# Two-layer trunk: scan and attention mixers, gated FFNs, norms, rotary tables

A Trainium2 kernel in Tile, and a series of changes to it. Each change is traced through the code, then its result is given.

`tile_trunk` builds one list of items from `even`, `ffn`, `odd` and `ffn`, and `drive` traces them in order, calling `prep` and `fetch` for weights ahead of `compute` for each matmul unit. TensorE accumulates in four PSUM pools of two tiles each, VectorE and ScalarE evacuate it, and they and GpSimd normalise and combine in SBUF. The generator `s5_prep` is advanced by `back` between units of the first `ffn`, and it leaves its tables in tags `b`, `cx`, `tt`, `rc` and `rs`. In `odd`, `s5a` runs as four interleaved generators, and tables that are finished with give their tags to the attention tiles through `t5`. Tile derives the waits from the accesses to each tile and gives a slot at a tile's first write, while instructions that are not pinned may be reordered.

## The inputs

The reference program's inputs, by name, type and shape:

~~~text
x: float32 [1, 512, 1024]
positions: int32 [1, 512]
norm_mix: float32 [2, 1024]
ev_w_in: float32 [1, 1024, 5648]
ev_conv_w: float32 [1, 4, 1536]
ev_conv_b: float32 [1, 1536]
ev_dt_bias: float32 [1, 16]
ev_a_log: float32 [1, 16]
ev_d_skip: float32 [1, 16]
ev_gate_norm: float32 [1, 1024]
ev_lambdas: float32 [1, 4, 64]
ev_subln: float32 [1, 128]
ev_w_out: float32 [1, 2048, 1024]
od_w_in: float32 [1, 1024, 1184]
od_lam_re: float32 [1, 32, 64]
od_lam_im: float32 [1, 32, 64]
od_log_step: float32 [1, 32]
od_b_re: float32 [1, 32, 64, 16]
od_b_im: float32 [1, 32, 64, 16]
od_c_re: float32 [1, 32, 16, 64]
od_c_im: float32 [1, 32, 16, 64]
od_d_skip: float32 [1, 512]
od_w_glu: float32 [1, 512, 512]
od_b_glu: float32 [1, 512]
od_q_norm: float32 [1, 384]
od_w_uq: float32 [1, 384, 768]
od_kv_norm: float32 [1, 256]
od_w_ukv: float32 [1, 256, 1024]
od_w_out: float32 [1, 1024, 1024]
norm_ffn: float32 [2, 1024]
ffn_gate: float32 [2, 1024, 2816]
ffn_up: float32 [2, 1024, 2816]
ffn_down: float32 [2, 2816, 1024]
norm_final: float32 [1024]
~~~

## The kernel

This version passes the check below. Parts that the changes do not touch are left out, as marked.

~~~python
import math
from contextlib import ExitStack
import numpy as np
import concourse.bass as bass
import concourse.tile as tile
from concourse import mybir
from concourse._compat import with_exitstack
F32 = mybir.dt.float32
F32R = mybir.dt.float32r
BF16 = mybir.dt.bfloat16
I32 = mybir.dt.int32
AF = mybir.ActivationFunctionType
ALU = mybir.AluOpType
AX = mybir.AxisListType
PSUM = bass.MemoryType.PSUM
P = 128
T = 512
D = 1024
KD = D // P
EPS = 1e-6
PAD, PAD5 = 320, 112
FFN = 2816
NH = FFN // P
MAGIC = 12582912.0
NEG = -1.0e30
LAM_INIT = 0.8 - 0.6 * math.exp(-0.3 * 0)
PAR = {}
# ... lines 28 to 33 left out
NPAR = _off
CST = {}
# ... lines 36 to 39 left out
NCST = _off
# ... lines 41 to 51 left out
    def cols(c0, n=P):
        return np.arange(c0, c0 + n)
    def row(flat, name, mat, c0, ncol, k0=0, nk=8, per=2):
        us = [(mat, k0, nk, cols(c0 + j, min(P, ncol - j))) for j in range(0, ncol, P)]
        for j in range(0, len(us), per):
            c[f"{name}{j}"] = (flat, us[j:j + per])
# ... lines 58 to 79 left out
    def heads(per, h0, nh, c0, n):
        return np.concatenate([cols(per * h + c0, n) for h in range(h0, h0 + nh)])
# ... lines 82 to 91 left out
PARTS = (8, 7, 7)
CHUNKS = _chunks()
CH, WLEN = {}, {}
# ... lines 95 to 98 left out
def _bc(ap, shape, axis):
    return ap.unsqueeze(axis).broadcast_to(shape)
class Trunk:
    def __init__(self, ctx, tc, a, out):
        self.ctx, self.tc, self.nc, self.a, self.out = ctx, tc, tc.nc, a, out
        self.n = 0
    def nm(self, s):
        self.n += 1
        return f"{s}_{self.n}"
    def pool(self, ctx, name, bufs=1, space=None):
        kw = {} if space is None else {"space": space}
        return ctx.enter_context(self.tc.tile_pool(name=name, bufs=bufs, **kw))
    def t(self, pool, shape, tag, dt=F32, bufs=None):
        kw = {} if bufs is None else {"bufs": bufs}
        return pool.tile(shape, dt, tag=tag, name=self.nm(tag), **kw)
    def par(self, name, i=0, n=1):
        o = PAR[name][0] + i
        return self.par_sb[:, o:o + n]
    def cst(self, name):
        o, w = CST[name]
        return self.cst_sb[:, o:o + w]
    def ps(self, tag):
        return self.t(self.pp[tag], [P, T], tag)
    def sm_tile(self):
        return self.ps("tp")
# ... lines 124 to 151 left out
    def units(self, name, n, xs, evac, per=2, tags=("mm",), j0=0):
        return [self.unit(f"{name}{j - j % per}", j % per, xs, (lambda ps, j=j: evac(j + j0, ps)), tags)
                for j in range(n)]
# ... lines 155 to 195 left out
    def later(self, n, *fs):
        for j, f in enumerate(fs):
            self.queue.append([n * (j + 1), f])
# ... lines 199 to 203 left out
    def release(self):
        held, self.held = self.held, None
        for evac, ps in held:
            evac(ps)
    def drive(self, items):
        us = [x for x in items if isinstance(x, dict)]
        nxt = {id(u): v for u, v in zip(us, us[1:])}
        seen = set()
        for u in us:
            if u["keep"] is None or u["keep"] not in seen:
                self.left[u["key"]] = self.left.get(u["key"], 0) + 1
            seen.add(u["keep"])
        self.order = list(self.left)
        self.prep(us[0])
        for x in items:
            if isinstance(x, dict):
                if id(x) in nxt:
                    self.prep(nxt[id(x)])
                self.fetch()
                self.compute(x)
            else:
                x()
        self.flush()
    @staticmethod
    def weave(us, fs):
# ... lines 229 to 234 left out
        return out + fs[k:]
    def stat_add(self, st, src, pool=None, tag="sacc"):
        nc = self.nc
        if st["acc"] is None:
            st["acc"] = self.t(pool or self.stp, [P, T], tag)
            nc.scalar.activation(out=st["acc"], in_=src, func=AF.Square)
        else:
            sq = self.t(self.tmp, [P, T], "sq")
            nc.scalar.activation(out=sq, in_=src, func=AF.Square)
            self.padd(st["acc"], st["acc"], sq)
    def regroup(self, out, src):
        d = self.t(self.dram, [P, T], "regroup", bufs=4)
        self.nc.sync.dma_start(out=d, in_=src)
# ... lines 248 to 250 left out
    def padd(self, out, x, y, op=ALU.add):
        self.nc.gpsimd.tensor_tensor(out=out, in0=x, in1=y, op=op)
    def rsqrt_small(self, ms, w, tag):
# ... lines 254 to 262 left out
        V = nc.vector
# ... lines 264 to 271 left out
        return r
    def rstd_tm(self, acc, n, tag="rs", pre=None, scale=1.0):
        nc = self.nc
        ps = self.sm_tile()
# ... lines 276 to 288 left out
    def rstd_row(self, rtm, dst=None):
# ... lines 290 to 297 left out
        return dst
    def split_x(self, pool, tag, src, g, tags=None):
        nc = self.nc
        th, tl = tags or (tag + "h", tag + "l")
# ... lines 302 to 311 left out
    def norm_in(self, i, st, g):
        self.xn[i] = self.split_x(self.xnp, f"x{i}", self.h[i], self.par(g, i))
        self.stat_add(st, self.h[i])
# ... lines 315 to 317 left out
        def one():
            E["rtm"] = self.rstd_tm(E["st"]["acc"], D)
# ... lines 320 to 326 left out
    def setup(self):
        nc, ctx = self.nc, self.ctx
        cp = self.cp = self.pool(ctx, "const")
        self.stp = self.pool(ctx, "stp")
        pad = self.pool(ctx, "pad")
        self.hp = self.pool(ctx, "hp")
# ... lines 333 to 336 left out
        nc.gpsimd.memset(self.t(pad, [P, PAD], "pad")[:, 0:1], 0.0)
        self.pp = {n: self.pool(ctx, "ps_" + n, b, PSUM) for n, b in (("mm", 2), ("sc", 2), ("tp", 2), ("po", 2))}
        self.n_unit = 0
        self.raws, self.kept, self.left = {}, {}, {}
# ... lines 341 to 353 left out
        self.rowb = self.t(cp, [P, 32], "rowb")
        nc.scalar.dma_start(out=self.rowb, in_=self.a["rowp"].broadcast_to([P, 32]))
        self.sel = self.t(cp, [64, 16], "sel", F32R)
        nc.scalar.copy(out=self.sel, in_=self.cst("sel")[0:64, :])
# ... lines 358 to 371 left out
    def first_squares(self, sq):
        nc = self.nc
        for i in range(KD):
            nc.scalar.activation(out=sq[i], in_=self.h[i], func=AF.Square)
            if i % 2:
                nc.vector.tensor_tensor(out=sq[i], in0=sq[i], in1=sq[i - 1], op=ALU.add)
                if i > 1:
                    nc.vector.tensor_tensor(out=sq[i], in0=sq[i], in1=sq[i - 2], op=ALU.add)
        return {"acc": sq[KD - 1]}
    @staticmethod
    def run(gen):
        for _ in gen:
            pass
    def turns(self, f, ang, tmp, w=T, pool=False):
        v = self.nc.vector
        e = self.nc.gpsimd if pool else v
        hi, lo, g, r = tmp
        v.tensor_copy(out=hi, in_=ang)
        hf = hi.bitcast(F32)
        e.tensor_tensor(out=lo, in0=ang, in1=hf, op=ALU.subtract)
        for n, (src, c) in enumerate(((hf, INV2PI[0]), (lo, INV2PI[0]), (hf, INV2PI[1]))):
            yield
            v.tensor_scalar(out=g, in0=src, scalar1=c, scalar2=None, op0=ALU.mult)
            v.tensor_scalar(out=r, in0=g, scalar1=MAGIC, scalar2=MAGIC, op0=ALU.add, op1=ALU.subtract)
            if n == 0:
                e.tensor_tensor(out=f, in0=g, in1=r, op=ALU.subtract)
            else:
                e.tensor_tensor(out=g, in0=g, in1=r, op=ALU.subtract)
                e.tensor_tensor(out=f, in0=f, in1=g, op=ALU.add)
        yield
        v.scalar_tensor_tensor(out=f, in0=lo, scalar=INV2PI[1], in1=f, op0=ALU.mult, op1=ALU.add)
        v.scalar_tensor_tensor(out=f, in0=ang, scalar=INV2PI[2], in1=f, op0=ALU.mult, op1=ALU.add)
        self.wrap(f, r, pool)
    def wrap(self, f, r, pool=False):
        v = self.nc.vector
        e = self.nc.gpsimd if pool else v
        v.tensor_scalar(out=r, in0=f, scalar1=MAGIC, scalar2=MAGIC, op0=ALU.add, op1=ALU.subtract)
        e.tensor_tensor(out=f, in0=f, in1=r, op=ALU.subtract)
        v.tensor_scalar(out=f, in0=f, scalar1=-0.4999999, scalar2=0.4999999, op0=ALU.max, op1=ALU.min)
    def rope_tables(self, cos, sin, invf, sg, tmp, pool=False):
        nc = self.nc
        posi = tmp[0].bitcast(I32)
        self.tc.keep_in_program_order(nc.scalar.dma_start(out=posi, in_=self.a["positions"].broadcast_to([P, T])))
        ang = tmp[1]
        self.tc.keep_in_program_order(nc.vector.tensor_copy(out=ang, in_=posi))
        nc.vector.tensor_scalar(out=ang, in0=ang, scalar1=invf, scalar2=None, op0=ALU.mult)
        yield from self.turns(cos, ang, tmp[2:5] + [tmp[0]], T, pool)
        yield
        self.sincos(cos, cos, sin, sg, tmp[1])
    def sincos(self, f, cos, sin, sg, tmp):
        nc = self.nc
        nc.scalar.activation(out=sin, in_=f, func=AF.Sin, scale=sg)
        nc.scalar.activation(out=tmp, in_=f, func=AF.Abs)
        nc.scalar.activation(out=cos, in_=tmp, func=AF.Sin, bias=self.halfpi, scale=-2.0 * math.pi)
    def even(self, E):
        nc, a = self.nc, self.a
        V, A, G, PE = nc.vector, nc.scalar, nc.gpsimd, nc.tensor
        ident = self.ident
        xs8 = lambda: self.xn
        ctx = ExitStack()
        sp = ssp = None
        def t2(tag, dt=F32, bufs=None):
            return self.t(sp, [P, T], tag, dt, bufs)
        def sm(tag, w=64, dt=F32, bufs=None):
            return self.t(ssp, [P, w], "s_" + tag, dt, bufs)
        def start():
            nonlocal sp, ssp
            sp, ssp = self.pool(ctx, "ev"), self.pool(ctx, "evs")
            self.load_x()
            self.held = []
# ... lines 442 to 451 left out
        def rope_step():
            next(E["rope"], None)
        def ropes():
            for n in ("cos", "sin"):
                V.tensor_tensor(out=self.rope[n], in0=self.rope[n], in1=E["rbc"], op=ALU.mult)
        def raw_tile():
            return self.t(ssp, [P, T + 4], "qraw", bufs=2)
# ... lines 459 to 558 left out
        def v8(x):
            return x.rearrange("p (h d) -> p h d", h=8)
# ... lines 561 to 631 left out
        def gate_norm():
            E["grt"] = self.rstd_tm(gst["acc"], D, "gs")
        def gate_row():
            E["gbc"] = self.t(self.stp, [P, T], "rbc")
            self.rstd_row(E["grt"], E["gbc"])
        def gate_split(j):
            hi = ("bc0", "bc1", "bc2", "bc3", "hs00", "hs01", "hs02", "hs10")[j]
            ya[j] = self.split_x(sp, "ya", xs[j], self.par("gn", j), (hi, f"xdt{j}"))
        vt, qs, ks = [None] * 8, [None] * 8, [None] * 8
        W = {}
# ... lines 642 to 675 left out
        R = (slice(0, 64), slice(64, 128))
# ... lines 677 to 711 left out
        def scores(hd, qb):
            (qa, q2), (k1, k2) = qs[hd], ks[hd]
            if qb == 3:
                W["ss", hd] = sm("ss", 8, bufs=2)
            ss = W["ss", hd]
            n = (qb + 1) * P
            qsl = slice(qb * P, (qb + 1) * P)
            nm = sm("nmx", 2, bufs=2)
            pp = W["pp", hd, qb] = [t2(((("md1", "xs7"), ("hs12", "pp1")) if hd > 2 else (("md1", "fx0"), ("fx1", "pp1")))[c][qb % 2])
                                    for c in range(2)]
            for c in range(2):
                ps = self.ps("sc")
                PE.matmul(ps[:, :n], lhsT=qa[c][:, qsl], rhs=k1[c][:, :n], start=True, stop=False)
                PE.matmul(ps[:, :n], lhsT=q2[c][:, qsl], rhs=k2[c][:, :n], start=False, stop=True)
                V.tensor_reduce(out=nm[:, c:c + 1], in_=ps[:, :n], axis=AX.X, op=ALU.max, negate=True)
                A.activation(out=pp[c][:, :n], in_=ps[:, :n], func=AF.Exp, bias=nm[:, c:c + 1],
                             accum_out=ss[:, 2 * qb + c:2 * qb + c + 1])
            rr = sm("rr", 1, bufs=2)
            V.reciprocal(out=rr, in_=ss[:, 2 * qb + 1:2 * qb + 2])
            V.scalar_tensor_tensor(out=rr, in0=ss[:, 2 * qb:2 * qb + 1], scalar=E["nlam"], in1=rr, op0=ALU.mult,
                                   op1=ALU.mult)
            V.scalar_tensor_tensor(out=pp[0][:, :n], in0=pp[1][:, :n], scalar=rr, in1=pp[0][:, :n], op0=ALU.mult,
                                   op1=ALU.add)
# ... lines 735 to 788 left out
        def ev_ob(j, ps):
            V.tensor_tensor(out=self.h[j], in0=self.h[j], in1=ps, op=ALU.add)
            self.norm_in(j, st2, "nf0")
        L = lambda f, *x: (lambda: f(*x))
# ... lines 793 to 838 left out
    def ffn(self, l, E, gain, back=None):
        nc, a = self.nc, self.a
        V, A, G = nc.vector, nc.scalar, nc.gpsimd
        ctx = ExitStack()
        xs8 = lambda: self.xn
        F = {}
        st2 = E["st2"] = {"acc": None}
        mt = ("mm", "sc")
        def start():
            F["p"] = self.pool(ctx, f"ff{l}")
            self.norm_done(E)
        def ev_g(j, ps):
            gt = F["gt", j] = self.t(F["p"], [P, T], "gt", bufs=2)
            V.tensor_tensor(out=gt, in0=ps, in1=E["rbc"], op=ALU.mult)
            A.activation(out=gt, in_=gt, func=AF.Silu)
            self.padd(gt, gt, E["rbc"], ALU.mult)
        def ev_u(j, ps):
            gt = F["gt", j]
            V.tensor_tensor(out=gt, in0=ps, in1=gt, op=ALU.mult)
            F["hid"].append(self.split_x(F["p"], f"hid{j}", gt, None))
        items, j0 = [], 0
        for pi, nj in enumerate(PARTS):
            if pi == 0:
                items.append(start)
            items.append(lambda: F.__setitem__("hid", []))
            for j in range(nj):
                items += [self.unit(f"g{l}_{j0 + j}", n, xs8, (lambda ps, j=j, e=e: e(j, ps)), mt)
                          for n, e in enumerate((ev_g, ev_u))]
                if back is not None:
                    items.append(back)
            last = pi == len(PARTS) - 1
            def ev(i, ps, last=last):
                V.tensor_tensor(out=self.h[i], in0=self.h[i], in1=ps, op=ALU.add)
                if last:
                    self.norm_in(i, st2, gain)
            if last and gain == "nfin":
                def du(i, hfs):
                    return self.unit(f"d{l}_{pi}_{i - i % 2}", i % 2, None, None, body=self.last_down(i, hfs, F),
                                     keep=i or None)
                items.append(du(0, (0, 1)))
                for hf in range(2):
                    items += [du(i, (hf,)) for i in range(1, KD)]
                    items.append(lambda hf=hf: self.later(1, lambda: self.finish(hf)))
                continue
            for u in self.units(f"d{l}_{pi}_", KD, lambda: F["hid"], ev, tags=mt):
                items.append(u)
                if back is not None:
                    items.append(back)
            j0 += nj
        items += [self.flush, ctx.close]
        return items
    def last_down(self, i, hfs, F):
        nc = self.nc
        n = 256 * len(hfs)
        def f_(hi, lo):
# ... lines 894 to 896 left out
            h = self.h[i][:, cs]
            nc.vector.tensor_tensor(out=h, in0=h, in1=ps[:, 0:n], op=ALU.add)
            for hf in hfs:
                self.last_norm(i, hf)
        return f_
    def last_norm(self, i, hf):
# ... lines 903 to 907 left out
        if i == KD - 1:
            nc.vector.tensor_tensor(out=sq, in0=h, in1=h, op=ALU.mult)
        else:
            nc.scalar.activation(out=sq, in_=h, func=AF.Square)
# ... lines 912 to 915 left out
        def g_():
            ps = self.sm_tile()
            for b in range(2):
                nc.tensor.transpose(ps[:, b * P:(b + 1) * P], hg[:, b * P:(b + 1) * P], self.ident)
            nc.vector.tensor_copy(out=self.otm[:, 2 * hf:2 * hf + 2, i * P:(i + 1) * P],
                                  in_=ps[:, 0:256].rearrange("p (b f) -> p b f", b=2))
        self.later(1 if i == KD - 1 else 2, g_)
    def finish(self, hf):
# ... lines 924 to 926 left out
        for b in range(2):
            for n, x in enumerate(acc):
                nc.tensor.matmul(ps[:, b:b + 1], lhsT=x[:, b * P:(b + 1) * P], rhs=self.ones[:, 0:1],
                                 start=n == 0, stop=n == len(acc) - 1)
        ms = self.t(self.stp, [P, 2], "rsm")
        nc.vector.tensor_scalar(out=ms, in0=ps[:, 0:2], scalar1=1.0 / D, scalar2=EPS, op0=ALU.mult, op1=ALU.add)
        r = self.rsqrt_small(ms, 2, "rs")
        for b in range(2):
            for n in range(2):
# ... lines 936 to 938 left out
                else:
                    nc.vector.tensor_scalar(out=o, in0=o, scalar1=r[:, b:b + 1], scalar2=None, op0=ALU.mult)
                (nc.scalar if n else nc.sync).dma_start(out=self.out[t:t + P, n * T:(n + 1) * T], in_=o)
    def exp_small(self, pool, x, w, tag):
        V = self.nc.vector
        y = self.t(pool, [P, w], tag + "y")
        n = self.t(pool, [P, w], tag + "n")
        r = self.t(pool, [P, w], tag + "r")
        i = self.t(pool, [P, w], tag + "i", I32)
        V.tensor_scalar(out=y, in0=x, scalar1=-87.3, scalar2=88.3, op0=ALU.max, op1=ALU.min)
        V.tensor_scalar(out=n, in0=y, scalar1=1.0 / math.log(2.0), scalar2=MAGIC, op0=ALU.mult, op1=ALU.add)
        V.tensor_scalar(out=n, in0=n, scalar1=MAGIC, scalar2=None, op0=ALU.subtract)
        V.scalar_tensor_tensor(out=r, in0=n, scalar=-0.693359375, in1=y, op0=ALU.mult, op1=ALU.add)
        V.scalar_tensor_tensor(out=r, in0=n, scalar=2.12194440e-4, in1=r, op0=ALU.mult, op1=ALU.add)
        V.tensor_scalar(out=y, in0=r, scalar1=1.0 / 5040, scalar2=1.0 / 720, op0=ALU.mult, op1=ALU.add)
        for c in (1.0 / 120, 1.0 / 24, 1.0 / 6, 0.5, 1.0, 1.0):
            V.tensor_tensor(out=y, in0=y, in1=r, op=ALU.mult)
            V.tensor_scalar(out=y, in0=y, scalar1=c, scalar2=None, op0=ALU.add)
        V.tensor_scalar(out=n, in0=n, scalar1=127.0, scalar2=None, op0=ALU.add)
        V.tensor_copy(out=i, in_=n)
        V.tensor_scalar(out=i, in0=i, scalar1=23, scalar2=None, op0=ALU.logical_shift_left)
        V.tensor_tensor(out=y, in0=y, in1=i.bitcast(F32), op=ALU.mult)
        return y
    def s5_prep(self, sp, tp):
        nc = self.nc
        V, A, G, PE = nc.vector, nc.scalar, nc.gpsimd, nc.tensor
        S = self.s5 = {}
        nc.gpsimd.memset(self.t(tp, [P, PAD5], "pad5")[:, 0:1], 0.0)
        raw = self.t(tp, [P, 4, 16, 16], "bcraw")
        nc.sync.dma_start(out=raw.rearrange("p a q h -> p (a q h)"), in_=self.a["s5bc"])
        cidx = self.t(tp, [P, P], "cidx")
        nc.sync.dma_start(out=cidx, in_=self.a["cidx"])
        def sm(tag, dt=F32, w=16):
            return self.t(tp, [P, w], "p_" + tag, dt)
        lre, lim = self.par("lre", 0, 16), self.par("lim", 0, 16)
        dl = self.exp_small(tp, self.par("lst", 0, 16), 16, "pe")
        yield
        xr, th = sm("xr"), sm("th")
        V.tensor_tensor(out=xr, in0=lre, in1=dl, op=ALU.mult)
        V.tensor_tensor(out=th, in0=lim, in1=dl, op=ALU.mult)
        yield
        r1 = self.exp_small(tp, xr, 16, "pe")
        f = sm("f")
        yield
        yield from self.turns(f, th, [sm("t0", F32R), sm("t1"), sm("t2"), sm("t3")], 16)
        yield
        f4 = sm("f4")
        V.tensor_scalar(out=f4, in0=f, scalar1=4.0, scalar2=None, op0=ALU.mult)
        self.wrap(f4, sm("t3"))
        f4h, f4l = sm("f4h", F32R), sm("f4l")
        V.tensor_copy(out=f4h, in_=f4)
        V.tensor_tensor(out=f4l, in0=f4, in1=f4h.bitcast(F32), op=ALU.subtract)
        yield
        pw = self.t(tp, [P, 2, 5, 16], "p_pw")
        cs, sn = sm("cs"), sm("sn")
        self.sincos(f, cs, sn, 2.0 * math.pi, sm("t0"))
        V.memset(pw[:, 0, 0, :], 1.0)
        V.memset(pw[:, 1, 0, :], 0.0)
        V.tensor_tensor(out=pw[:, 0, 1, :], in0=r1, in1=cs, op=ALU.mult)
        V.tensor_tensor(out=pw[:, 1, 1, :], in0=r1, in1=sn, op=ALU.mult)
        m1, m2 = sm("m1"), sm("m2")
        def cmul(ore, oim, xre, xim, yre, yim):
            V.tensor_tensor(out=m1, in0=xre, in1=yre, op=ALU.mult)
            V.tensor_tensor(out=m2, in0=xim, in1=yim, op=ALU.mult)
            V.tensor_tensor(out=ore, in0=m1, in1=m2, op=ALU.subtract)
            V.tensor_tensor(out=m1, in0=xre, in1=yim, op=ALU.mult)
            V.tensor_tensor(out=m2, in0=xim, in1=yre, op=ALU.mult)
            V.tensor_tensor(out=oim, in0=m1, in1=m2, op=ALU.add)
        for j in range(2, 5):
            yield
            x, y = (j // 2, j - j // 2)
            cmul(pw[:, 0, j, :], pw[:, 1, j, :], pw[:, 0, x, :], pw[:, 1, x, :], pw[:, 0, y, :], pw[:, 1, y, :])
        r4 = S["r4"] = self.t(self.stp, [P, 16], "s5r4")
        V.tensor_tensor(out=r4, in0=r1, in1=r1, op=ALU.mult)
        V.tensor_tensor(out=r4, in0=r4, in1=r4, op=ALU.mult)
        yield
        am, li, den, co = sm("am"), sm("li"), sm("den"), self.t(tp, [P, 2, 4, 16], "p_co")
        V.tensor_scalar(out=am, in0=pw[:, 0, 1, :], scalar1=-1.0, scalar2=None, op0=ALU.add)
        V.tensor_tensor(out=den, in0=lre, in1=lre, op=ALU.mult)
        V.tensor_tensor(out=li, in0=lim, in1=lim, op=ALU.mult)
        V.tensor_tensor(out=den, in0=den, in1=li, op=ALU.add)
        V.reciprocal(out=den, in_=den)
        V.tensor_scalar(out=li, in0=lim, scalar1=-1.0, scalar2=None, op0=ALU.mult)
        c0r, c0i = sm("c0r"), sm("c0i")
        cmul(c0r, c0i, am, pw[:, 1, 1, :], lre, li)
        V.tensor_tensor(out=co[:, 0, 3, :], in0=c0r, in1=den, op=ALU.mult)
        V.tensor_tensor(out=co[:, 1, 3, :], in0=c0i, in1=den, op=ALU.mult)
        for i in range(3):
            yield
            cmul(co[:, 0, i, :], co[:, 1, i, :], co[:, 0, 3, :], co[:, 1, 3, :], pw[:, 0, 3 - i, :],
                 pw[:, 1, 3 - i, :])
        yield
        S["b"] = [[None] * 4 for _ in range(2)]
        S["cx"] = [[None] * 4 for _ in range(2)]
        S["tt"], S["rc"], S["rs"] = [None] * 4, [None] * 4, [None] * 4
        tmps = [self.t(tp, [P, 4, 16], f"p_x{n}") for n in range(2)]
        def expand(dst, cre, cim, n, src, neg):
            for j in range(n):
                if j == 2:
                    yield
                for ri in range(2):
                    V.tensor_tensor(out=tmps[0], in0=src[0], in1=_bc((cre if ri == 0 else cim)(j), [P, 4, 16], 2),
                                    op=ALU.mult)
                    V.tensor_tensor(out=tmps[1], in0=src[1], in1=_bc((cim if ri == 0 else cre)(j), [P, 4, 16], 2),
                                    op=ALU.mult)
                    for g in range(2):
                        rows = slice(64 * g, 64 * g + 64)
                        o = dst[ri][rows, :, j, 16 * g:16 * g + 16]
                        if ri == 0:
                            V.tensor_tensor(out=o, in0=tmps[0][rows], in1=tmps[1][rows], op=ALU.subtract)
                        elif neg:
                            V.scalar_tensor_tensor(out=o, in0=tmps[0][rows], scalar=-1.0, in1=tmps[1][rows],
                                                   op0=ALU.mult, op1=ALU.subtract)
                        else:
                            V.tensor_tensor(out=o, in0=tmps[0][rows], in1=tmps[1][rows], op=ALU.add)
        for Q in range(4):
            q0 = 4 * Q
            e = [self.t(tp, [P, 4, 4, 32], f"p_e{ri}") for ri in range(2)]
            cx = [self.t(sp, [P, 4, 5, 32], f"cx{ri}{Q}") for ri in range(2)]
            for x in e + cx:
                V.memset(x, 0.0)
            yield from expand(e, lambda j: co[:, 0, j, q0:q0 + 4], lambda j: co[:, 1, j, q0:q0 + 4], 4,
                   [raw[:, 0, q0:q0 + 4, :], raw[:, 1, q0:q0 + 4, :]], False)
            yield
            yield from expand(cx, lambda j: pw[:, 0, j, q0:q0 + 4], lambda j: pw[:, 1, j, q0:q0 + 4], 5,
                   [raw[:, 2, q0:q0 + 4, :], raw[:, 3, q0:q0 + 4, :]], True)
            yield
            for ri in range(2):
                ps = self.sm_tile()
                for q in range(4):
                    PE.transpose(ps[:, q * P:(q + 1) * P], e[ri][:, q].rearrange("p i c -> p (i c)"), self.ident)
                S["b"][ri][Q] = self.t(sp, [P, T], f"b{ri}{Q}")
                A.copy(out=S["b"][ri][Q], in_=ps)
                S["cx"][ri][Q] = cx[ri]
            pk = self.sm_tile()
            for ri in range(2):
                for q in range(4):
                    PE.matmul(pk[32 * q:32 * q + 32, 0:P], lhsT=e[ri][:, q, 3, :],
                              rhs=cx[ri][:, q, 0:4, :].rearrange("p j c -> p (j c)"), start=ri == 0, stop=ri == 1)
            tt = S["tt"][Q] = self.t(sp, [P, 4, P], f"tt{Q}")
            G.memset(tt, 0.0)
            for i in range(4):
                for q in range(4):
                    A.copy(out=tt[32 * i:32 * i + 32, q, 32 * i:P], in_=pk[32 * q:32 * q + 32, 0:P - 32 * i])
            yield
            c_, s_ = self.t(sp, [P, 4, P], f"rc{Q}"), self.t(sp, [P, 4, P], f"rs{Q}")
            ci = _bc(cidx, [P, 4, P], 1)
            V.tensor_tensor(out=s_, in0=_bc(f4h.bitcast(F32)[:, q0:q0 + 4], [P, 4, P], 2), in1=ci, op=ALU.mult)
            V.tensor_scalar(out=c_, in0=s_, scalar1=MAGIC, scalar2=MAGIC, op0=ALU.add, op1=ALU.subtract)
            V.tensor_tensor(out=s_, in0=s_, in1=c_, op=ALU.subtract)
            V.tensor_tensor(out=c_, in0=_bc(f4l[:, q0:q0 + 4], [P, 4, P], 2), in1=ci, op=ALU.mult)
            V.tensor_tensor(out=c_, in0=c_, in1=s_, op=ALU.add)
            self.wrap(c_, s_)
            yield
            rt = self.t(tp, [P, 4, P], "p_rt")
            A.activation(out=s_, in_=c_, func=AF.Sin, scale=2.0 * math.pi)
            A.activation(out=rt, in_=c_, func=AF.Abs)
            A.activation(out=c_, in_=rt, func=AF.Sin, bias=self.halfpi, scale=-2.0 * math.pi)
            S["rc"][Q], S["rs"][Q] = c_, s_
            yield
        self.rope = {n: self.t(self.cp, [P, T], "rope_" + n) for n in ("cos", "sin")}
        b4 = raw.rearrange("p a q h -> p (a q h)")
        tq = [x.rearrange("p a b c -> p (a b c)") for x in e]
        tq += [self.t(tp, [P, 4, P], "p_rt", F32R).rearrange("p a b -> p (a b)"), b4[:, 0:T], b4[:, T:2 * T]]
        yield from self.rope_tables(self.rope["cos"], self.rope["sin"], self.cst("if32"), self.cst("sg32"), tq)
    def odd(self, E):
        nc, a = self.nc, self.a
        V, A, G, PE = nc.vector, nc.scalar, nc.gpsimd, nc.tensor
        ident = self.ident
        xs8 = lambda: self.xn
        ctx = ExitStack()
        sp = None
        def start():
            nonlocal sp
            sp = self.pool(ctx, "od")
            self.dram = self.pool(ctx, "swap", space=bass.MemoryType.DRAM)
            self.norm_done(E)
        def t2(tag, dt=F32, bufs=None, shape=None):
            return self.t(sp, shape or [P, T], tag, dt, bufs)
        def t5(tag, dt=F32):
            return self.t(E["s5p"], [P, T], tag, dt)
        u4, yf = [None] * 4, [None] * 4
# ... lines 1121 to 1123 left out
                            in1=E["rbc"].rearrange("p (c i) -> p i c", i=4), op=ALU.mult)
            u4[Q] = t2(f"u4{Q}", shape=[P, 4, P])
            self.regroup(u4[Q], us)
        def v4(x):
            return x.rearrange("p (q c) -> p q c", q=4)[:, :, 0:P - 1]
        def s5a(Q):
            S = self.s5
            pb = [self.ps("po") for _ in range(2)]
            for ri in range(2):
                for q in range(4):
                    PE.matmul(pb[ri][:, q * P:(q + 1) * P], lhsT=S["b"][ri][Q][:, q * P:(q + 1) * P],
                              rhs=u4[Q][:, q, :], start=True, stop=True)
            c_, s_ = (S[n][Q].rearrange("p q c -> p (q c)") for n in ("rc", "rs"))
            t = [t2(x, F32R if Q == 1 else F32) if Q < 3 else t5(x)
                 for x in (("t0", "t1", "t2", "t3"), ("cq1h", "cq1l", "cq2h", "cq2l"), ("t0", "t1", "t2", "t3"),
                           ("rc0", "rs0", "rc1", "rs1"))[Q]]
            if Q == 1:
                t = [x.bitcast(F32) for x in t]
            V.tensor_tensor(out=t[0], in0=pb[0], in1=c_, op=ALU.mult)
            V.tensor_tensor(out=t[1], in0=pb[1], in1=s_, op=ALU.mult)
            V.tensor_tensor(out=t[2], in0=pb[1], in1=c_, op=ALU.mult)
            V.tensor_tensor(out=t[3], in0=pb[0], in1=s_, op=ALU.mult)
            self.padd(t[0], t[0], t[1])
            self.padd(t[2], t[2], t[3], ALU.subtract)
            yield
            for q in range(4):
                for x in (t[0], t[2]):
                    V.tensor_tensor_scan(x[:, q * P:(q + 1) * P],
                                         S["r4"][:, 4 * Q + q:4 * Q + q + 1].broadcast_to([P, P]),
                                         x[:, q * P:(q + 1) * P], 0.0, op0=ALU.mult, op1=ALU.add)
            yield
            if Q == 1:
                hr, hi = (t5(f"b{ri}0").rearrange("p (q c) -> p q c", q=4) for ri in range(2))
            elif Q == 3:
                hr, hi = (t2(f"t{ri}", shape=[P, 4, P]) for ri in range(2))
            else:
                hr, hi = t2("hr", shape=[P, 4, P]), t2("hi", shape=[P, 4, P])
# ... lines 1161 to 1167 left out
            G.tensor_tensor(out=hi[:, :, 1:P], in0=hi[:, :, 1:P], in1=v4(t[3]), op=ALU.add)
            yield
            ps = self.ps("sc")
            for q in range(4):
                o = ps[:, q * P:(q + 1) * P]
                PE.matmul(o, lhsT=S["tt"][Q][:, q, :], rhs=u4[Q][:, q, :], start=True, stop=False)
                PE.matmul(o, lhsT=S["cx"][0][Q][:, q, 1:5, :].rearrange("p j c -> p (j c)"), rhs=hr[:, q, :],
                          start=False, stop=False)
                PE.matmul(o, lhsT=S["cx"][1][Q][:, q, 1:5, :].rearrange("p j c -> p (j c)"), rhs=hi[:, q, :],
                          start=False, stop=True)
            yy = t2("us", bufs=2)
# ... lines 1179 to 1187 left out
        def ev_c(lst, tag, st_, gain):
            def f_(j, ps):
                lst[j] = self.split_x(sp, f"{tag}{j}", ps, self.par(gain, j))
                if tag == "cq":
                    self.stat_add(st_, ps, sp, "scq")
                else:
                    self.stat_add(st_, ps)
# ... lines 1195 to 1201 left out
        def ev_kr(_, ps):
            x = t2("us", bufs=2)[0:32, :]
            V.tensor_tensor(out=x, in0=ps[0:32, :], in1=E["rbc"][0:32, :], op=ALU.mult)
            E["krot"] = t5("cx10")[0:32, :]
            rot(x, 32, E["krot"])
        def rows_k():
            E["rk"] = self.rstd_tm(sk_["acc"], 256, "rk", E["rtm"])
        def rows_k2():
            E["rkb"] = self.rstd_row(E["rk"], self.t(self.stp, [P, T], "sacc"))
        def rows_q():
            E["rq"] = self.rstd_tm(sq_["acc"], 384, "rq", E["rtm"], 96.0 ** -0.5)
        def rows_q2():
            E["rqb"] = self.rstd_row(E["rq"], t2("scq"))
        vt = [None] * 4
        def values(hi, lo):
            for b in range(4):
                ps = self.ps("sc")
                bs = slice(b * P, (b + 1) * P)
                for k in range(2):
                    PE.matmul(ps, lhsT=ck[k][0][:, bs], rhs=hi[:, k, :], start=k == 0, stop=False)
                    PE.matmul(ps, lhsT=ck[k][1][:, bs], rhs=hi[:, k, :], start=False, stop=False)
                    PE.matmul(ps, lhsT=ck[k][0][:, bs], rhs=lo[:, k, :], start=False, stop=k == 1)
                vt[b] = t5(f"b0{b}")
                A.activation(out=vt[b], in_=ps, func=AF.Identity, scale=E["rk"][:, b:b + 1])
        qr, qk = [None, None], [None] * 4
        def ev_qr(half):
            def f_(ps):
                x = t2("us", bufs=2)
                V.tensor_tensor(out=x, in0=ps, in1=E["rqb"], op=ALU.mult)
                qr[half] = t5(f"tt{2 + half}")
                rot(x, P, qr[half])
            return f_
        def ev_qk(m, n):
            def f_(ps):
                if qk[m] is None:
                    qk[m] = [None, None]
                if m < 2:
                    x = [t5(f"{('b1', 'rc')[n]}{2 * (m % 2) + hh}") for hh in range(2)]
                    for hh in range(2):
                        A.dma_start(out=x[hh][96:100, :], in_=a["cmask"][4 * n:4 * n + 4, :])
                else:
                    x = qk[m - 2][n]
                qk[m][n] = x
                for hh in range(2):
                    rw = slice(64 * hh, 64 * hh + 64)
                    V.tensor_tensor(out=x[hh][0:64, :], in0=ps[rw, :], in1=E[("rqb", "rkb")[n]][rw, :], op=ALU.mult)
                    h4 = (2 * m + hh) % 4
                    src = qr[m // 2][32 * h4:32 * h4 + 32, :] if n == 0 else E["krot"]
                    A.copy(out=x[hh][64:96, :], in_=src)
            return f_
        yd = [None] * 4
        W = {}
        def scores(m, qb):
            n = (qb + 1) * P
            nm, ss, rr = (self.t(self.stp, [P, 2], x, bufs=2) for x in ("nmx", "ssum", "rsum"))
            pp = W["pp", m, qb] = [t5(f"rs{2 * (qb % 2) + hh}") for hh in range(2)]
            for hh in range(2):
                ps = self.ps("sc")
                PE.matmul(ps[:, :n], lhsT=qk[m][0][hh][0:100, qb * P:(qb + 1) * P],
                          rhs=qk[m][1][hh][0:100, :n], start=True, stop=True)
                V.tensor_reduce(out=nm[:, hh:hh + 1], in_=ps[:, :n], axis=AX.X, op=ALU.max, negate=True)
                A.activation(out=pp[hh][:, :n], in_=ps[:, :n], func=AF.Exp, bias=nm[:, hh:hh + 1],
                             accum_out=ss[:, hh:hh + 1])
            V.reciprocal(out=rr, in_=ss)
            V.tensor_scalar(out=pp[0][:, :n], in0=pp[0][:, :n], scalar1=rr[:, 0:1], scalar2=None, op0=ALU.mult)
            A.mul(out=pp[1][:, :n], in_=pp[1][:, :n], mul=rr[:, 1:2])
        def flip(m, qb):
            n = (qb + 1) * P
            pp = W["pp", m, qb]
            pt = W["pt", m, qb] = [t5(f"tt{hh}") if qb % 2 else t2(f"u4{hh}") for hh in range(2)]
            for hh in range(2):
                tp = self.sm_tile()
                for kb in range(qb + 1):
                    PE.transpose(tp[:, kb * P:(kb + 1) * P], pp[hh][:, kb * P:(kb + 1) * P], ident)
                (A.copy if hh else V.tensor_copy)(out=pt[hh][:, :n], in_=tp[:, :n])
        def attend(m, qb):
            if qb == 3:
                W["po", m] = self.ps("po")
            po, pt = W["po", m], W["pt", m, qb]
            for kb in range(qb + 1):
                for hh in range(2):
                    h = 2 * m + hh
                    PE.matmul(po[64 * hh:64 * hh + 64, qb * P:(qb + 1) * P], lhsT=vt[kb][:, 64 * h:64 * h + 64],
                              rhs=pt[hh][:, kb * P:(kb + 1) * P], start=kb == 0, stop=kb == qb)
            if qb:
                return
            hi, lo = (t5(f"cx{n}{3 - m}", F32R) for n in range(2))
            A.copy(out=hi, in_=po)
            V.tensor_tensor(out=lo, in0=po, in1=hi.bitcast(F32), op=ALU.subtract)
            yd[m] = (hi, lo)
        yh, yc = [None] * 4, [None] * 4
        def y_split(Q):
            yh[Q] = self.split_x(self.xnp, f"x{Q}", yf[Q], None)
# ... lines 1295 to 1304 left out
        def ev_oc(j, ps):
            V.tensor_tensor(out=self.h[j], in0=self.h[j], in1=ps, op=ALU.add)
        st2 = E["st2"] = {"acc": None}
        def ev_od(j, ps):
            V.tensor_tensor(out=self.h[j], in0=self.h[j], in1=ps, op=ALU.add)
            self.norm_in(j, st2, "nf1")
        L = lambda f, *x: (lambda *y: f(*x, *y))
# ... lines 1312 to 1316 left out
        ukr = [self.unit("cr", 1, xs8, L(ev_kr, 0))]
        lq, lk = lambda: cq, lambda: ck
        def uqr(half):
            return self.unit(("vq", "qn0")[half], (1, 4)[half], lq, ev_qr(half))
        def uqk(m):
            return [self.unit(f"qn{m - m % 2}", 2 * (m % 2) + n, (lq, lk)[n], ev_qk(m, n)) for n in range(2)]
        uv = self.unit("vq", 0, None, None, body=values)
        gens = {}
        def s5(*Qs):
# ... lines 1326 to 1330 left out
            return f_
        items = [start] + uu[:3] + [s5(0), uu[3], s5(0), uck[0], s5(1, 0), uck[1], lambda: self.later(2, rows_k, rows_k2),
                                    s5(1), ucq[0], s5(1), s5(0), ucq[1], s5(2), ucq[2], s5(2, 1),
                                    lambda: self.later(1, rows_q)]
        qk0, qk1 = uqk(0), uqk(1)
        items += ukr + [s5(3, 2), uv, s5(3, 2), qk0[1], qk1[1], rows_q2, uqr(0), s5(3), qk0[0], s5(3), qk1[0], uqr(1)]
        steps = [(m, qb) for m in range(4) for qb in (3, 2, 1, 0)]
        def stage(n):
# ... lines 1339 to 1346 left out
            return f_
        ug = self.units("gl", 4, lambda: yh, ev_glu, 4)
        uc = self.units("yc", 8, lambda: yc, ev_oc, 4)
        at = [stage(n) for n in range(19)]
        items += [L(y_split, Q) for Q in range(4)] + ug + at[:4]
        items += self.weave(uqk(2), at[4:8])
        items += self.weave(uc[:3] + uqk(3), at[8:12])
        items += self.weave(uc[3:], at[12:])
        items += self.units("yd", 8, lambda: yd, ev_od, 4)
        items += [self.flush, ctx.close]
        return items
@with_exitstack
def tile_trunk(ctx, tc, a, out):
# ... lines 1360 to 1367 left out
    def back():
        next(E2["prep"], None)
    def close_s5t():
        for _ in E2["prep"]:
            pass
        c3.close()
        E2["st"] = E1["st2"]
    def open_fin():
        c2.close()
        k.finp = k.pool(c4, "fin")
        k.otm = k.t(k.finp, [P, 4, D], "otm")
        E3["st"] = E2["st2"]
    items = k.even(E0) + [open_s5] + k.ffn(0, E1, "nm1", back) + [close_s5t]
    items += k.odd(E2) + [open_fin] + k.ffn(1, E3, "nfin")
    k.fin = [[], []]
    k.drive(items)
    c4.close()
def _cols(v):
    return np.ascontiguousarray(np.asarray(v).reshape(-1, P).T)
def pack(i):
    i = {k: np.asarray(v) for k, v in i.items()}
    f = np.float32
    par = np.zeros((P, NPAR), f)
    def put(n, v):
        o, w = PAR[n]
        par[:v.shape[0], o:o + w] = v
    put("nm0", _cols(i["norm_mix"][0]))
    put("nm1", _cols(i["norm_mix"][1]))
    put("nf0", _cols(i["norm_ffn"][0]))
    put("nf1", _cols(i["norm_ffn"][1]))
    put("nfin", _cols(i["norm_final"]))
# ... lines 1399 to 1410 left out
    put("d4", np.tile(i["od_d_skip"][0].reshape(16, 32).T, (4, 1)))
    cst = np.zeros((P, NCST), f)
    def putc(n, v):
        o, w = CST[n]
        cst[:, o:o + w] = v
    r = np.arange(P)
    putc("ident", np.eye(P))
    mask = (r[:, None] <= r[None, :]).astype(f)
    cidx = np.ascontiguousarray(np.broadcast_to(r[None, :], (P, P))).astype(f)
    if64 = (10000.0 ** (-np.arange(32) * (2.0 / 64))).astype(f)
    if32 = (10000.0 ** (-np.arange(16) * (2.0 / 32))).astype(f)
# ... lines 1422 to 1432 left out
    bc = np.concatenate([_t16(i["od_b_re"][0]), _t16(i["od_b_im"][0]),
                         _t16(i["od_c_re"][0].transpose(0, 2, 1)), _t16(i["od_c_im"][0].transpose(0, 2, 1))], axis=1)
    arrays = {"xt": i["x"][0].T, "positions": i["positions"], "par": par, "cst": cst, "mask": mask, "cidx": cidx,
              "rowp": rowp, "s5bc": bc, "cmask": cm}
    mats = {n: i[n][0] for n in ("ev_w_in", "ev_w_out", "od_w_in", "od_w_glu", "od_w_uq", "od_w_ukv", "od_w_out")}
# ... lines 1438 to 1447 left out
def _t16(v):
    return v.reshape(16, P, 16).transpose(1, 0, 2).reshape(P, 256)
def kernel(**inputs):
    import concourse.bacc as _bacc
    import concourse.tile as _tile
    from concourse.bass_utils import run_bass_kernel_spmd as _run
    arrays = pack(inputs)
    nc = _bacc.Bacc("TRN2", target_bir_lowering=False, num_devices=1, dynamic_dma_scratch_size=1024)
    aps, feed = {}, {}
    for n, v in arrays.items():
        feed[f"in_{n}_dram"] = v
        aps[n] = nc.dram_tensor(f"in_{n}_dram", v.shape, mybir.dt.from_np(v.dtype), kind="ExternalInput").ap()
    out = nc.dram_tensor("out_0_dram", (T, D), F32, kind="ExternalOutput").ap()
# ... lines 1461 to 1465 left out
~~~

## The check

Each version is built for the chip and then run in the instruction-level simulator with its race detector on. The run must end, and the outputs must be finite and agree with the reference within bounds. A version can fail by a data race (a PSUM bank conflict among them), a semaphore race, a deadlock, NaN or inf, wrong values, a read of memory that it has not written, or a refusal by the build. The simulator fills memory that was never written with NaN and refuses most reads of bytes that still belong to an earlier tile. Tile gives a tile its slot at its first write; tiles of one tag take their slots in the order in which the code first writes them, while other ready work may be reordered; a deadlock over slots is found when the kernel is built.

## Change 1, to the kernel above

~~~diff
--- before.py
+++ after.py
@@ -411,9 +411,9 @@
     def rope_tables(self, cos, sin, invf, sg, tmp, pool=False):
         nc = self.nc
         posi = tmp[0].bitcast(I32)
-        self.tc.keep_in_program_order(nc.scalar.dma_start(out=posi, in_=self.a["positions"].broadcast_to([P, T])))
+        nc.scalar.dma_start(out=posi, in_=self.a["positions"].broadcast_to([P, T]))
         ang = tmp[1]
-        self.tc.keep_in_program_order(nc.vector.tensor_copy(out=ang, in_=posi))
+        nc.vector.tensor_copy(out=ang, in_=posi)
         nc.vector.tensor_scalar(out=ang, in0=ang, scalar1=invf, scalar2=None, op0=ALU.mult)
         yield from self.turns(cos, ang, tmp[2:5] + [tmp[0]], T, pool)
         yield
@@ -972,16 +972,13 @@
             return self.t(tp, [P, w], "p_" + tag, dt)
         lre, lim = self.par("lre", 0, 16), self.par("lim", 0, 16)
         dl = self.exp_small(tp, self.par("lst", 0, 16), 16, "pe")
-        yield
         xr, th = sm("xr"), sm("th")
         V.tensor_tensor(out=xr, in0=lre, in1=dl, op=ALU.mult)
         V.tensor_tensor(out=th, in0=lim, in1=dl, op=ALU.mult)
         yield
         r1 = self.exp_small(tp, xr, 16, "pe")
         f = sm("f")
-        yield
-        yield from self.turns(f, th, [sm("t0", F32R), sm("t1"), sm("t2"), sm("t3")], 16)
-        yield
+        self.run(self.turns(f, th, [sm("t0", F32R), sm("t1"), sm("t2"), sm("t3")], 16))
         f4 = sm("f4")
         V.tensor_scalar(out=f4, in0=f, scalar1=4.0, scalar2=None, op0=ALU.mult)
         self.wrap(f4, sm("t3"))
@@ -1005,10 +1002,9 @@
             V.tensor_tensor(out=m2, in0=xim, in1=yre, op=ALU.mult)
             V.tensor_tensor(out=oim, in0=m1, in1=m2, op=ALU.add)
         for j in range(2, 5):
-            yield
             x, y = (j // 2, j - j // 2)
             cmul(pw[:, 0, j, :], pw[:, 1, j, :], pw[:, 0, x, :], pw[:, 1, x, :], pw[:, 0, y, :], pw[:, 1, y, :])
-        r4 = S["r4"] = self.t(self.stp, [P, 16], "s5r4")
+        r4 = S["r4"] = self.t(sp, [P, 16], "s5r4")
         V.tensor_tensor(out=r4, in0=r1, in1=r1, op=ALU.mult)
         V.tensor_tensor(out=r4, in0=r4, in1=r4, op=ALU.mult)
         yield
@@ -1024,7 +1020,6 @@
         V.tensor_tensor(out=co[:, 0, 3, :], in0=c0r, in1=den, op=ALU.mult)
         V.tensor_tensor(out=co[:, 1, 3, :], in0=c0i, in1=den, op=ALU.mult)
         for i in range(3):
-            yield
             cmul(co[:, 0, i, :], co[:, 1, i, :], co[:, 0, 3, :], co[:, 1, 3, :], pw[:, 0, 3 - i, :],
                  pw[:, 1, 3 - i, :])
         yield
@@ -1034,9 +1029,8 @@
         tmps = [self.t(tp, [P, 4, 16], f"p_x{n}") for n in range(2)]
         def expand(dst, cre, cim, n, src, neg):
             for j in range(n):
-                if j == 2:
-                    yield
                 for ri in range(2):
+                    x, y = src[ri], src[1 - ri]
                     V.tensor_tensor(out=tmps[0], in0=src[0], in1=_bc((cre if ri == 0 else cim)(j), [P, 4, 16], 2),
                                     op=ALU.mult)
                     V.tensor_tensor(out=tmps[1], in0=src[1], in1=_bc((cim if ri == 0 else cre)(j), [P, 4, 16], 2),
@@ -1057,10 +1051,10 @@
             cx = [self.t(sp, [P, 4, 5, 32], f"cx{ri}{Q}") for ri in range(2)]
             for x in e + cx:
                 V.memset(x, 0.0)
-            yield from expand(e, lambda j: co[:, 0, j, q0:q0 + 4], lambda j: co[:, 1, j, q0:q0 + 4], 4,
+            expand(e, lambda j: co[:, 0, j, q0:q0 + 4], lambda j: co[:, 1, j, q0:q0 + 4], 4,
                    [raw[:, 0, q0:q0 + 4, :], raw[:, 1, q0:q0 + 4, :]], False)
             yield
-            yield from expand(cx, lambda j: pw[:, 0, j, q0:q0 + 4], lambda j: pw[:, 1, j, q0:q0 + 4], 5,
+            expand(cx, lambda j: pw[:, 0, j, q0:q0 + 4], lambda j: pw[:, 1, j, q0:q0 + 4], 5,
                    [raw[:, 2, q0:q0 + 4, :], raw[:, 3, q0:q0 + 4, :]], True)
             yield
             for ri in range(2):
@@ -1136,7 +1130,7 @@
             c_, s_ = (S[n][Q].rearrange("p q c -> p (q c)") for n in ("rc", "rs"))
             t = [t2(x, F32R if Q == 1 else F32) if Q < 3 else t5(x)
                  for x in (("t0", "t1", "t2", "t3"), ("cq1h", "cq1l", "cq2h", "cq2l"), ("t0", "t1", "t2", "t3"),
-                           ("rc0", "rs0", "rc1", "rs1"))[Q]]
+                           ("tt0", "rs0", "tt1", "rs1"))[Q]]
             if Q == 1:
                 t = [x.bitcast(F32) for x in t]
             V.tensor_tensor(out=t[0], in0=pb[0], in1=c_, op=ALU.mult)
@@ -1236,7 +1230,8 @@
                 if qk[m] is None:
                     qk[m] = [None, None]
                 if m < 2:
-                    x = [t5(f"{('b1', 'rc')[n]}{2 * (m % 2) + hh}") for hh in range(2)]
+                    x = [t5((("b10", "b11"), ("rc0", "rc1"), ("b12", "b13"), ("rc2", "rs2"))[2 * m + n][hh])
+                         for hh in range(2)]
                     for hh in range(2):
                         A.dma_start(out=x[hh][96:100, :], in_=a["cmask"][4 * n:4 * n + 4, :])
                 else:
@@ -1254,7 +1249,7 @@
         def scores(m, qb):
             n = (qb + 1) * P
             nm, ss, rr = (self.t(self.stp, [P, 2], x, bufs=2) for x in ("nmx", "ssum", "rsum"))
-            pp = W["pp", m, qb] = [t5(f"rs{2 * (qb % 2) + hh}") for hh in range(2)]
+            pp = W["pp", m, qb] = [t5((("rs0", "rs1"), ("rc3", "rs3"))[qb % 2][hh]) for hh in range(2)]
             for hh in range(2):
                 ps = self.ps("sc")
                 PE.matmul(ps[:, :n], lhsT=qk[m][0][hh][0:100, qb * P:(qb + 1) * P],
@@ -1380,7 +1375,8 @@
     items = k.even(E0) + [open_s5] + k.ffn(0, E1, "nm1", back) + [close_s5t]
     items += k.odd(E2) + [open_fin] + k.ffn(1, E3, "nfin")
     k.fin = [[], []]
-    k.drive(items)
+    with tc.manual_schedule(engines={mybir.EngineType.DVE}):
+        k.drive(items)
     c4.close()
 def _cols(v):
     return np.ascontiguousarray(np.asarray(v).reshape(-1, P).T)
~~~

The change pins only VectorE to program order with `tc.manual_schedule`, drops the two `keep_in_program_order` calls, moves `r4` into `sp`, removes several yields from `s5_prep`, and renames tags in `odd`. Two things are to be checked: whether all readers of the old `tt`, `rc` and `rs` tiles precede their slots' new writers in VectorE's order, and whether the unpinned `posi` load always reaches the pinned `tensor_copy`.

`s5a` has three yields, so four parts, and `items` names each `Q` in four `s5` entries. `S["tt"][0]` and `S["tt"][1]` are last read in part four of `s5a(0)` and `s5a(1)`, the latter at `s5(2, 1)`. The new `tt0`, `rs0`, `tt1`, `rs1` are first written later, at the first `s5(3, 2)`. `ev_qk(0, 1)` takes `rc0`, `rc1` of those two finished generators; `ev_qk(1, 1)` takes `rc2`, `rs2`, and `s5a(2)` ends at the second `s5(3, 2)`, before `qk1[1]`. `scores` takes `rs0`, `rs1`, `rc3`, `rs3` behind the last `s5(3)`. Every old reader comes first.

In `s5_prep`, `tmp[0]` is the last `e[0]`, which already has its slot. The load follows that tile's VectorE writes, transposes and `pk` matmuls, all traced earlier. The copy reads the same tile, so it waits for the load, and nothing the load needs stands behind the copy.

Without its only yield `expand` is a plain function, `self.run` drains `turns`, and `r4` lives in `sp` beside the tables `s5a` reads.

Verdict: it passes the check.

Result: the version passed the check.

## Change 2, to the kernel above

This one passes the check and is taken as given; a later change starts from it.

~~~diff
--- before.py
+++ after.py
@@ -411,9 +411,9 @@
     def rope_tables(self, cos, sin, invf, sg, tmp, pool=False):
         nc = self.nc
         posi = tmp[0].bitcast(I32)
-        self.tc.keep_in_program_order(nc.scalar.dma_start(out=posi, in_=self.a["positions"].broadcast_to([P, T])))
+        nc.scalar.dma_start(out=posi, in_=self.a["positions"].broadcast_to([P, T]))
         ang = tmp[1]
-        self.tc.keep_in_program_order(nc.vector.tensor_copy(out=ang, in_=posi))
+        nc.vector.tensor_copy(out=ang, in_=posi)
         nc.vector.tensor_scalar(out=ang, in0=ang, scalar1=invf, scalar2=None, op0=ALU.mult)
         yield from self.turns(cos, ang, tmp[2:5] + [tmp[0]], T, pool)
         yield
@@ -1136,7 +1136,7 @@
             c_, s_ = (S[n][Q].rearrange("p q c -> p (q c)") for n in ("rc", "rs"))
             t = [t2(x, F32R if Q == 1 else F32) if Q < 3 else t5(x)
                  for x in (("t0", "t1", "t2", "t3"), ("cq1h", "cq1l", "cq2h", "cq2l"), ("t0", "t1", "t2", "t3"),
-                           ("rc0", "rs0", "rc1", "rs1"))[Q]]
+                           ("tt0", "rs0", "tt1", "rs1"))[Q]]
             if Q == 1:
                 t = [x.bitcast(F32) for x in t]
             V.tensor_tensor(out=t[0], in0=pb[0], in1=c_, op=ALU.mult)
@@ -1236,7 +1236,8 @@
                 if qk[m] is None:
                     qk[m] = [None, None]
                 if m < 2:
-                    x = [t5(f"{('b1', 'rc')[n]}{2 * (m % 2) + hh}") for hh in range(2)]
+                    x = [t5((("b10", "b11"), ("rc0", "rc1"), ("b12", "b13"), ("rc2", "rs2"))[2 * m + n][hh])
+                         for hh in range(2)]
                     for hh in range(2):
                         A.dma_start(out=x[hh][96:100, :], in_=a["cmask"][4 * n:4 * n + 4, :])
                 else:
@@ -1254,7 +1255,7 @@
         def scores(m, qb):
             n = (qb + 1) * P
             nm, ss, rr = (self.t(self.stp, [P, 2], x, bufs=2) for x in ("nmx", "ssum", "rsum"))
-            pp = W["pp", m, qb] = [t5(f"rs{2 * (qb % 2) + hh}") for hh in range(2)]
+            pp = W["pp", m, qb] = [t5((("rs0", "rs1"), ("rc3", "rs3"))[qb % 2][hh]) for hh in range(2)]
             for hh in range(2):
                 ps = self.ps("sc")
                 PE.matmul(ps[:, :n], lhsT=qk[m][0][hh][0:100, qb * P:(qb + 1) * P],
@@ -1380,7 +1381,8 @@
     items = k.even(E0) + [open_s5] + k.ffn(0, E1, "nm1", back) + [close_s5t]
     items += k.odd(E2) + [open_fin] + k.ffn(1, E3, "nfin")
     k.fin = [[], []]
-    k.drive(items)
+    with tc.manual_schedule():
+        k.drive(items)
     c4.close()
 def _cols(v):
     return np.ascontiguousarray(np.asarray(v).reshape(-1, P).T)
~~~

## Change 3, to the kernel above

~~~diff
--- before.py
+++ after.py
@@ -411,9 +411,9 @@
     def rope_tables(self, cos, sin, invf, sg, tmp, pool=False):
         nc = self.nc
         posi = tmp[0].bitcast(I32)
-        self.tc.keep_in_program_order(nc.scalar.dma_start(out=posi, in_=self.a["positions"].broadcast_to([P, T])))
+        nc.scalar.dma_start(out=posi, in_=self.a["positions"].broadcast_to([P, T]))
         ang = tmp[1]
-        self.tc.keep_in_program_order(nc.vector.tensor_copy(out=ang, in_=posi))
+        nc.vector.tensor_copy(out=ang, in_=posi)
         nc.vector.tensor_scalar(out=ang, in0=ang, scalar1=invf, scalar2=None, op0=ALU.mult)
         yield from self.turns(cos, ang, tmp[2:5] + [tmp[0]], T, pool)
         yield
@@ -1380,7 +1380,8 @@
     items = k.even(E0) + [open_s5] + k.ffn(0, E1, "nm1", back) + [close_s5t]
     items += k.odd(E2) + [open_fin] + k.ffn(1, E3, "nfin")
     k.fin = [[], []]
-    k.drive(items)
+    with tc.manual_schedule():
+        k.drive(items)
     c4.close()
 def _cols(v):
     return np.ascontiguousarray(np.asarray(v).reshape(-1, P).T)
~~~

The change runs `k.drive(items)` under `tc.manual_schedule()` for all engines and drops the two `keep_in_program_order` calls, leaving the tags in `odd` unchanged. Two things are to be checked: whether `s5a(3)` issues its last reads of `rc0`, `rc1` and `rc3` before `ev_qk` first writes new tiles there, and whether the `posi` load and its `tensor_copy` can both issue at their program positions.

`s5a` has three yields, so four parts, and `items` enters `Q` 3 four times: `s5(3, 2)` twice, then `s5(3)` twice, behind `qk0[1], qk1[1], rows_q2, uqr(0)`. Part one puts `t[0]` in tag `rc0`, part two scans it, and part three, at the first `s5(3)`, makes `hr` and `hi` from the scan. Before that, `qk0[1]` runs `ev_qk(0, 1)`, whose tag expression gives a new tile in `rc0`, first written by `A.dma_start(out=x[hh][96:100, :], ...)`. `t5` passes no `bufs`, and `pool` defaults to one slot.

With every engine in program order, the scalar queue stops at that load, because `t[0]` holds the slot. VectorE stops at its write of `x[hh][0:64, :]` in the same unplaced tile. Part three's VectorE work stands behind that write, so `t[0]` is never read out and `rc0` is never freed. `qk1[1]` would meet the same fault in `rc3`, the `c_` of `s5a(3)`, but it is traced after `qk0[1]`.

The `posi` pair belongs to `rope_tables`, traced before `odd`, and needs only earlier instructions; it issues and decides nothing.

Verdict: it deadlocks.

Result: the version deadlocked.

~~~text
DeadlockException: Deadlock detected!
Tile rc0_1581_8398 (needed by I-8400, InstDMACopy from kernel.py::1241) is waiting for a slot of tag 'rc0' of pool 's5' (bufs=1); all of that tag's slots are held by rc0_1558_8293.
Tile raw_1585_8410 (needed by I-8411, InstDMACopy from kernel.py::127) is waiting for a slot of tag 'raw' of pool 'wraw' (bufs=2); all of that tag's slots are held by raw_1500_7992, raw_1532_8146.
If the tiles on a line above must be live at the same time, raise bufs= for their tag or give some of them another tag.
  line 1462, in kernel: with _tile.TileContext(nc) as tc:
~~~

## Change 4, on top of change 2

~~~diff
--- before.py
+++ after.py
@@ -1381,7 +1381,7 @@
     items = k.even(E0) + [open_s5] + k.ffn(0, E1, "nm1", back) + [close_s5t]
     items += k.odd(E2) + [open_fin] + k.ffn(1, E3, "nfin")
     k.fin = [[], []]
-    with tc.manual_schedule():
+    with tc.manual_schedule(engines={mybir.EngineType.DVE}):
         k.drive(items)
     c4.close()
 def _cols(v):
~~~

The change narrows `tc.manual_schedule()` from all engines to VectorE alone, so the other engines' instructions may be reordered again. Two things are to be checked: whether the `posi` load on the scalar queue, now free to move, always gets its slot and completes for the pinned `tensor_copy` into `ang`, and whether no pinned VectorE write in `odd` needs a slot that a later VectorE instruction frees.

In `s5_prep`, `posi` is a bitcast of `tmp[0]`, the `e[0]` of the last `Q`, which received its slot at `V.memset(x, 0.0)`. The load therefore asks for no new slot. It follows `expand`'s writes, four transposes and four `pk` matmuls on that tile, all traced in front of the copy. Reordering cannot cross these edges. The copy reads the loaded bytes and waits for the completion count, and the Trainium skill's page "DMA: Bandwidth & Descriptors" states that the full 16 means all data landed.

`s5a` has four parts, and each `Q` has four `s5` entries. `s5a(3)` first writes `tt0`, `rs0`, `tt1`, `rs1` at the first `s5(3, 2)`, behind the fourth entries of 0 and 1. `ev_qk(0, 1)` uses `rc0`, `rc1` of the same finished generators, and `ev_qk(1, 1)` uses `rc2`, `rs2` after `s5a(2)` ended at the second `s5(3, 2)`. `scores` in `rs0`, `rs1`, `rc3`, `rs3` and `flip` in `tt0`, `tt1` follow the last `s5(3)`. Each of these slots is freed by instructions traced before its new tile's first write.

Verdict: it passes the check.

Result: the version passed the check.
